# A change to a kernel

A Trainium2 kernel in Tile. Each change is traced through the code before it is run; then its result is given, and at the end why.

## The inputs

From the reference program:

~~~python
D_MODEL = 1024
BATCH = 1
SEQ = 1024
DEPTH = 1
CHUNK = 64
Q_BLOCK = 128
PLE_DIM = 256
ROPE_THETA = 10000.0
DA_HEADS = 4
DA_QK_DIM = 64
DA_V_DIM = 128
DA_QK_W = DA_HEADS * 2 * DA_QK_DIM
DA_V_W = DA_HEADS * DA_V_DIM
ML_HEADS = 4
ML_DIM = 128
ML_W = ML_HEADS * ML_DIM
ML_CONV = 4
D_FF = 2816
FF_CONV = 3
EPS = 1e-6
IN_SIZES = (DA_QK_W, DA_QK_W, DA_V_W, 2 * ML_W, ML_W, ML_W, 2 * ML_HEADS, D_MODEL, D_MODEL)
N_IN = DA_QK_W * 2 + DA_V_W + 2 * ML_W + ML_W + ML_W + 2 * ML_HEADS + 2 * D_MODEL
kernel_name = "diffattn_mlstm_gated_hybrid_block"
_first_inputs = setup_inputs
_narrow_inputs = setup_inputs
~~~

The reference program's inputs, by name, type and shape:

~~~text
x: float32 [1, 1024, 1024]
p: float32 [1, 1, 1024, 256]
norm1_g: float32 [1, 1024]
w_in: float32 [1, 1024, 5640]
b_if: float32 [1, 8]
conv_m_w: float32 [1, 4, 1024]
lam_q1: float32 [1, 64]
lam_k1: float32 [1, 64]
lam_q2: float32 [1, 64]
lam_k2: float32 [1, 64]
da_norm_g: float32 [1, 128]
ml_norm_g: float32 [1, 128]
w_ya: float32 [1, 512, 1024]
w_yb: float32 [1, 512, 1024]
w_o: float32 [1, 1024, 1024]
norm2_g: float32 [1, 1024]
w_up: float32 [1, 1024, 5632]
conv_f_w: float32 [1, 3, 2816]
conv_f_b: float32 [1, 2816]
w_down: float32 [1, 2816, 1024]
w_ple: float32 [1, 256, 1024]
w_pg: float32 [1, 1024, 1024]
final_g: float32 [1024]
~~~

## The kernel

This version passes the check below. Parts that the changes do not touch are left out, as marked.

~~~python
import math
from contextlib import ExitStack
import numpy as np
import concourse.bass as bass
import concourse.tile as tile
from concourse import mybir
from concourse._compat import with_exitstack
F32 = mybir.dt.float32
F32R = mybir.dt.float32r
AF = mybir.ActivationFunctionType
ALU = mybir.AluOpType
AX = mybir.AxisListType
PSUM = bass.MemoryType.PSUM
DRAM = bass.MemoryType.DRAM
P = 128
D = 1024
S = 1024
HALF = 512
KD = D // P
NTB = S // P
H = 4
CHUNK = 64
PLE = 256
D_FF = 2816
NFF = D_FF // P
# ... lines 26 to 28 left out
NEG = -3.0e38
MASKED = -1.0e30
T_Q, T_K, T_VA, T_QM, T_KM, T_VM, T_OM, T_GA, T_GB = 0, 4, 8, 12, 16, 20, 24, 28, 36
_VEC_COLS = {}
_vec_n = 0
for _name, _w in (
    ("g1", KD), ("g2", KD), ("gf", KD),
    ("cm", 8 * 4), ("cf", NFF * 3), ("cb", NFF),
    ("gda", 1), ("gml", 1), ("bi", 1), ("bf", 1),
):
    _VEC_COLS[_name] = (_vec_n, _vec_n + _w)
    _vec_n += _w
N_VEC = _vec_n
@with_exitstack
def block_kernel(ctx: ExitStack, tc: tile.TileContext, a: dict, out: bass.AP):
    nc = tc.nc
    PE, ACT, DVE, POOL, SP = nc.tensor, nc.scalar, nc.vector, nc.gpsimd, nc.sync
    cst = ctx.enter_context(tc.tile_pool(name="cst", bufs=1))
    wp = ctx.enter_context(tc.tile_pool(name="wp", bufs=3))
# ... lines 48 to 59 stand in the diff
    ident = cst.tile([P, P], F32, tag="ident", name="ident")
    SP.dma_start(out=ident, in_=a["ident"])
    ones = cst.tile([P, P], F32, tag="ones", name="ones")
    DVE.memset(ones, 1.0)
    mhalf = cst.tile([P, NTB], F32, tag="mhalf", name="mhalf")
    DVE.memset(mhalf, -0.5)
# ... lines 66 to 75 stand in the diff
            (lo_eng or DVE).tensor_tensor(out=lo, in0=src, in1=hi.bitcast(F32), op=ALU.subtract)
        else:
            ACT.activation(out=hi, in_=src, func=AF.Copy, scale=scale)
            DVE.scalar_tensor_tensor(
                out=lo, in0=src, scalar=scale, in1=hi.bitcast(F32), op0=ALU.mult, op1=ALU.subtract)
    def load_w(dram, nk, cols=P, lo_eng=None):
        pieces = []
        k0 = 0
        while k0 < nk:
            n = min(4, nk - k0)
            wf = wp.tile([P, 4, P], F32, tag="wf", name="wf")
            wh = wp.tile([P, 4, P], F32R, tag="wh", name="wh")
            wl = wp.tile([P, 4, P], F32R, tag="wl", name="wl")
            SP.dma_start(out=wf[:, :n, :cols], in_=dram[:, k0:k0 + n, :])
            split(wh[:, :n, :cols], wl[:, :n, :cols], wf[:, :n, :cols], lo_eng=lo_eng or POOL)
            for k in range(n):
# ... lines 92 to 110 stand in the diff
        for i, tb in enumerate(tbs):
            PE.matmul(pcol[:, i:i + 1], ss[:, i * P:(i + 1) * P], ones[:, 0:1], start=True, stop=True)
        ms = cst.tile([P, NTB], F32, tag="rms_ms", name="ms")
        DVE.tensor_scalar(out=ms[:, :n], in0=pcol[:, :n], scalar1=1.0 / D, scalar2=EPS, op0=ALU.mult, op1=ALU.add)
        POOL.tensor_tensor(out=dst[:, tbs[0]:tbs[0] + n], in0=ms[:, :n], in1=mhalf[:, :n], op=ALU.pow)
    def rms_bcast(cols, tbs, dst, name):
        for q in range(0, len(tbs), 4):
            pbc = mid(f"pbc_{name}")
            for i, tb in enumerate(tbs[q:q + 4]):
                dg = cst.tile([P, P], F32, tag="rms_dg", name="dg", bufs=2)
                DVE.tensor_scalar(out=dg, in0=ident, scalar1=cols[:, tb:tb + 1], scalar2=None, op0=ALU.mult)
                PE.matmul(pbc[:, i * P:(i + 1) * P], ones, dg, start=True, stop=True)
            n = len(tbs[q:q + 4])
            ACT.activation(out=dst[:, q * P:(q + n) * P], in_=pbc[:, :n * P], func=AF.Copy)
    def sumsq(ss, src, first, pool, n=S):
        if first:
            ACT.activation(out=ss, in_=src, func=AF.Square)
        else:
            sq = pool.tile([P, n], F32, tag="sq", name="sq")
            ACT.activation(out=sq, in_=src, func=AF.Square)
            POOL.tensor_tensor(out=ss, in0=ss, in1=sq, op=ALU.add)
    ALL_TB = list(range(NTB))
    rstd = cst.tile([P, S], F32, tag="rstd", name="rstd1")
    rcol = cst.tile([P, NTB], F32, tag="rcol", name="rcol")
    first = {t: load_w(a["w_in"][t], KD, lo_eng=DVE) for t in (T_Q,)}
    xg = []
    with tc.tile_pool(name="ld", bufs=3) as ld:
        ss = ld.tile([P, S], F32, tag="ss", name="ss1", bufs=1)
        for k in range(KD):
            xt = ld.tile([P, S], F32, tag="xt", name="xt", bufs=6)
            SP.dma_start(out=xt, in_=a["xT"][k * P:(k + 1) * P, :])
            hi = xp.tile([P, S], F32R, tag="X", name="xh")
            lo = xp.tile([P, S], F32R, tag="X", name="xl")
            DVE.tensor_scalar(out=hi, in0=xt, scalar1=v("g1", k), scalar2=None, op0=ALU.mult)
            DVE.scalar_tensor_tensor(out=lo, in0=xt, scalar=v("g1", k), in1=hi.bitcast(F32),
                                     op0=ALU.mult, op1=ALU.subtract)
            sumsq(ss, xt, k == 0, ld)
# ... lines 148 to 201 stand in the diff
        PE.transpose(pr[0:32, P:2 * P], gcf[:, 32:64], ident)
        ig, fx = rows[0], rows[1]
        DVE.tensor_scalar(out=ig, in0=pr[0:32, 0:P], scalar1=v("bi")[0:32], scalar2=None, op0=ALU.add)
        DVE.tensor_scalar(out=fx, in0=pr[0:32, P:2 * P], scalar1=v("bf")[0:32], scalar2=None, op0=ALU.add)
        y, z, z2, pz = rows[2:6]
        DVE.scalar_tensor_tensor(out=y, in0=fx, scalar=-1.0, in1=fx, op0=ALU.mult, op1=ALU.max)
        ACT.activation(out=y, in_=y, func=AF.Exp, scale=-1.0)
        DVE.tensor_scalar(out=z, in0=y, scalar1=2.0, scalar2=None, op0=ALU.add)
        DVE.reciprocal(out=z, in_=z)
        DVE.tensor_tensor(out=z, in0=z, in1=y, op=ALU.mult)
        DVE.tensor_tensor(out=z2, in0=z, in1=z, op=ALU.mult)
        DVE.tensor_scalar(out=pz, in0=z2, scalar1=1.0 / 15.0, scalar2=None, op0=ALU.mult)
        for d in (13, 11, 9, 7, 5, 3):
            DVE.scalar_tensor_tensor(out=pz, in0=pz, scalar=1.0 / d, in1=z2, op0=ALU.add, op1=ALU.mult)
        DVE.scalar_tensor_tensor(out=pz, in0=pz, scalar=1.0, in1=z, op0=ALU.add, op1=ALU.mult)
        DVE.tensor_scalar(out=fx, in0=fx, scalar1=0.0, scalar2=None, op0=ALU.min)
        DVE.scalar_tensor_tensor(out=fx, in0=pz, scalar=-2.0, in1=fx, op0=ALU.mult, op1=ALU.add)
        b, u, ml = rows[2], rows[0], rows[3]
        DVE.tensor_tensor_scan(out=b, data0=ones[0:32, :], data1=fx, initial=0.0, op0=ALU.mult, op1=ALU.add)
        DVE.tensor_tensor(out=u, in0=ig, in1=b, op=ALU.subtract)
        DVE.tensor_tensor_scan(out=ml, data0=u, data1=u, initial=NEG, op0=ALU.max, op1=ALU.max)
# ... lines 223 to 231 stand in the diff
                out=mp[:, h * 8 + 1:h * 8 + 8], data0=el[:, h * 8:h * 8 + 7],
# ... lines 233 to 239 stand in the diff
        DVE.tensor_tensor(out=bm, in0=b, in1=nm_, op=ALU.subtract)
        ACT.activation(out=wi, in_=nm_, func=AF.Exp, bias=mpc)
        ACT.activation(out=em, in_=bm, func=AF.Exp, scale=-1.0)
        ACT.activation(out=wk, in_=u, func=AF.Exp, bias=nm_[:, P - 1:P])
        SP.dma_start(out=bc_d[0], in_=nm_)
        SP.dma_start(out=bc_d[1], in_=wi)
        pt = mid("pt")
        for i, r in enumerate((u, wk, em)):
            PE.transpose(pt[:, i * 32:(i + 1) * 32], r, ident[0:32, 0:32])
        ACT.activation(out=mg.rearrange("p a b -> p (a b)"), in_=pt[:, 0:96], func=AF.Copy)
# ... lines 250 to 256 stand in the diff
        SP.dma_start(out=sc_, in_=a["lam"].partition_broadcast(P))
        tab_c = at.tile([P, S], F32, tag="tabc", name="tab_c")
        tab_s = at.tile([P, S], F32, tag="tabs", name="tab_s")
        SP.dma_start(out=tab_c, in_=a["rope_c"])
        SP.dma_start(out=tab_s, in_=a["rope_s"])
        lp = at.tile([P, 2, 64], F32, tag="oh", name="lp", bufs=2)
        lr = at.tile([P, 2], F32, tag="lr", name="lr")
        lv = sc_.rearrange("p (m two d) -> p m two d", m=2, two=2)
        DVE.tensor_tensor(out=lp, in0=lv[:, :, 0, :], in1=lv[:, :, 1, :], op=ALU.mult)
        DVE.tensor_reduce(out=lr, in_=lp, axis=AX.X, op=ALU.add)
        ACT.activation(out=lr, in_=lr, func=AF.Exp)
# ... lines 268 to 340 stand in the diff
                    pt = mid("pt")
                    for j in range(j0, j1):
                        PE.transpose(pt[:, (j - j0) * P:(j - j0 + 1) * P], es[0][:, j * P:(j + 1) * P], ident)
                    ACT.activation(out=wT[:, j0 * P:j1 * P], in_=pt[:, :(j1 - j0) * P], func=AF.Copy)
                pav = mid("pav")
                for j in range(qb + 1):
                    PE.matmul(pav[:, :P], wT[:, j * P:(j + 1) * P], va[:, j, :], start=(j == 0), stop=(j == qb))
                oh = at.tile([P, P], F32, tag="oh", name="oh", bufs=2)
                DVE.tensor_scalar(out=oh, in0=pav[:, :P], scalar1=rr[:, 0:1], scalar2=None, op0=ALU.mult)
                s2 = at.tile([P, 1], F32, tag="s2", name="s2", bufs=3)
                osq = at.tile([P, P], F32, tag="osq", name="osq", bufs=2)
                ACT.activation(out=osq, in_=oh, func=AF.Square, accum_out=s2)
                DVE.tensor_scalar(out=s2, in0=s2, scalar1=1.0 / P, scalar2=EPS, op0=ALU.mult, op1=ALU.add)
                rn = at.tile([P, 1], F32, tag="rn", name="rn", bufs=3)
                POOL.tensor_tensor(out=rn, in0=s2, in1=mhalf[:, 0:1], op=ALU.pow)
# ... lines 356 to 366 stand in the diff
    yp = yp_ctx.enter_context(tc.tile_pool(name="yp", bufs=16))
    ao_hl = []
    for h in range(H):
        hi = yp.tile([P, S], F32R, tag="y", name="aoh")
        lo = yp.tile([P, S], F32R, tag="y", name="aol")
        split(hi, lo, aos[h])
        ao_hl.append((hi, lo))
# ... lines 374 to 410 stand in the diff
            dec = mw.tile([P, NTB], F32, tag="dec", name="dec", bufs=2)
            DVE.tensor_copy(out=dec, in_=wb.rearrange("p (c t) -> p c t", c=NTB)[:, :, P - 1])
            POOL.tensor_tensor(out=wb, in0=wb, in1=qT, op=ALU.mult)
            xb = work("xb")
            SP.dma_start(out=xb, in_=bc_d[0, g, :].rearrange("c t -> (c t)").partition_broadcast(P))
            xv = xb.rearrange("p (c t) -> p c t", c=NTB)
            POOL.tensor_tensor(out=xv, in0=xv, in1=mask.unsqueeze(1).to_broadcast([P, NTB, P]), op=ALU.add)
# ... lines 418 to 439 stand in the diff
                cs = slice(c * P, (c + 1) * P)
                pn = mid("pn")
                PE.matmul(pn[:, :P + 1], xb[:, cs], v1[:, c, :], start=True, stop=(c == 0))
                if c:
                    PE.matmul(pn[:, :P + 1], wb[:, cs], C, start=False, stop=True)
                ACT.activation(out=num[:, c, :], in_=pn[:, :P + 1], func=AF.Copy)
# ... lines 446 to 452 stand in the diff
                        DVE.scalar_tensor_tensor(out=Cn, in0=C, scalar=dec[:, c:c + 1], in1=pc[:, :P + 1],
                                                 op0=ALU.mult, op1=ALU.add)
                    C = Cn
            def col(name):
                return mw.tile([P, NTB], F32, tag=name, name=name, bufs=2)
            rd, mu, var = col("rd"), col("mu"), col("var")
            DVE.scalar_tensor_tensor(out=rd, in0=num[:, :, P], scalar=-1.0, in1=num[:, :, P], op0=ALU.mult, op1=ALU.max)
            DVE.tensor_tensor(out=rd, in0=rd, in1=mg[:, 2, g], op=ALU.max)
            DVE.reciprocal(out=rd, in_=rd)
            DVE.tensor_reduce(out=mu, in_=num[:, :, 0:P], axis=AX.X, op=ALU.add)
            DVE.tensor_scalar(out=mu, in0=mu, scalar1=-1.0 / P, scalar2=None, op0=ALU.mult)
            DVE.tensor_tensor(out=num[:, :, 0:P], in0=num[:, :, 0:P],
# ... lines 465 to 523 stand in the diff
        for h in range(KD):
            SP.dma_start(out=a["dbg"][h], in_=ya[h])
    xr = ctx.enter_context(tc.tile_pool(name="xr", bufs=8))
    hp = ctx.enter_context(tc.tile_pool(name="hp", bufs=16))
    x1, h2 = [], []
    with tc.tile_pool(name="n2", bufs=2) as n2:
        ss = n2.tile([P, S], F32, tag="ss", name="ss2", bufs=1)
# ... lines 531 to 544 stand in the diff
        rms_bcast(rcol, ALL_TB, rstd, "n2")
    with tc.tile_pool(name="ff", bufs=2) as ff:
        f0 = 0
# ... lines 548 to 580 stand in the diff
        hi = hp.tile([P, S], F32R, tag="h", name="x2h")
        lo = hp.tile([P, S], F32R, tag="h", name="x2l")
        split(hi, lo, x1[j])
        x2.append((hi, lo))
    with tc.tile_pool(name="fin", bufs=2) as fp:
        for k in range(PLE // P):
            t = xp.tile([P, S], F32, tag="X", name="pf")
            SP.dma_start(out=t, in_=a["pT"][k * P:(k + 1) * P, :])
            hi = xp.tile([P, S], F32R, tag="X", name="ph")
            lo = xp.tile([P, S], F32R, tag="X", name="pl")
            split(hi, lo, t)
            ph.append((hi, lo))
        for half in range(2):
            hs = slice(half * HALF, (half + 1) * HALF)
            tbs = ALL_TB[half * 4:half * 4 + 4]
            ss = fp.tile([P, HALF], F32, tag="ss", name="ss3", bufs=1)
# ... lines 597 to 609 stand in the diff
            rb = fp.tile([P, HALF], F32, tag="rb", name="rb")
            rms_bcast(rcol, tbs, rb, f"n3{half}")
            for j in range(KD):
                DVE.scalar_tensor_tensor(out=x1[j][:, hs], in0=x1[j][:, hs], scalar=v("gf", j), in1=rb,
                                         op0=ALU.mult, op1=ALU.mult)
                SP.dma_start(out=out[j * P:(j + 1) * P, hs], in_=x1[j][:, hs])
    ps_ctx.close()
def _tiles(w, order=None):
    k, n = w.shape
# ... lines 619 to 621 left out
def _layout(inp):
    f = {k: np.asarray(x) for k, x in inp.items()}
# ... lines 624 to 630 left out
    def put(name, arr):
        lo, hi = _VEC_COLS[name]
# ... lines 633 to 643 left out
    s_ = np.arange(P)
# ... lines 645 to 655 left out
        "w_ya": _tiles(f["w_ya"][0]),
        "w_yb": _tiles(f["w_yb"][0]),
        "w_o": _tiles(f["w_o"][0]),
        "w_up": _tiles(f["w_up"][0]),
        "w_down": _tiles(f["w_down"][0]),
# ... lines 661 to 677 left out
~~~

## The check

Each version is built for the chip and then run in the instruction-level simulator with its race detector on. The run must end, and the outputs must be finite and agree with the reference within bounds. A version can fail by a data race, a semaphore race, a deadlock, NaN or inf, wrong values, a read of memory that it has not written, or a refusal by the build. The simulator fills memory that was never written with NaN and refuses most reads of bytes that still belong to an earlier tile. Tile gives a tile its slot at its first write; tiles of one tag take their slots in the order in which the code first writes them, while other ready work may be reordered; a deadlock over slots is found when the kernel is built.

## Change 1, to the kernel above

~~~diff
--- before.py
+++ after.py
@@ -48,12 +48,11 @@
     xp = ctx.enter_context(tc.tile_pool(name="xp", bufs=16))
     ps_ctx = ExitStack()
     pools = {}
-    def psum_phase(tag, nbig, nmid):
+    def psum_phase(tag, **bufs):
         ps_ctx.close()
-        pools["big"] = ps_ctx.enter_context(tc.tile_pool(name=f"pb{tag}", bufs=nbig, space=PSUM))
-        if nmid:
-            pools["mid"] = ps_ctx.enter_context(tc.tile_pool(name=f"pm{tag}", bufs=nmid, space=PSUM))
-    psum_phase("a", 3, 2)
+        for kind, n in bufs.items():
+            pools[kind] = ps_ctx.enter_context(tc.tile_pool(name=f"ps_{kind}_{tag}", bufs=n, space=PSUM))
+    psum_phase("a", acc=2, mid=2, big=2)
     drp = ctx.enter_context(tc.tile_pool(name="drp", bufs=1, space=DRAM))
     vec = cst.tile([P, N_VEC], F32, tag="vec", name="vec")
     SP.dma_start(out=vec, in_=a["vecs"])
@@ -66,10 +65,14 @@
     def v(name, i=0, n=1):
         lo = _VEC_COLS[name][0] + i
         return vec[:, lo:lo + n]
+    def acc(name):
+        return pools["acc"].tile([P, HALF], F32, tag="acc", name=name)
+    def mid(name):
+        return pools["mid"].tile([P, HALF], F32, tag="mid", name=name)
     def big(name):
         return pools["big"].tile([P, S], F32, tag="big", name=name)
-    def mid(name):
-        return pools["mid"].tile([P, HALF], F32, tag="mid", name=name)
+    def half_slice(half):
+        return slice(half * HALF, (half + 1) * HALF)
     def split(hi, lo, src, scale=None, lo_eng=None):
         if scale is None:
             ACT.activation(out=hi, in_=src, func=AF.Copy)
@@ -92,19 +95,20 @@
                 pieces.append((wh[:, k, :cols], wl[:, k, :cols]))
             k0 += n
         return pieces
-    def gemm(ps, w, rhs, halves=(0, 1)):
-        for half in halves:
-            gemm_to(ps, half, w, rhs, half)
-    def gemm_to(ps, dst_half, w, rhs, half):
+    def gemm_half(w, rhs, half, name):
         n = len(w)
-        o = ps[:, dst_half * HALF:(dst_half + 1) * HALF]
-        c = slice(half * HALF, (half + 1) * HALF)
+        ps = acc(name)
+        c = half_slice(half)
         for k in range(n):
             wh, wl = w[k]
             xh, xl = rhs[k]
-            PE.matmul(o, wh, xh[:, c], start=(k == 0), stop=False)
-            PE.matmul(o, wh, xl[:, c], start=False, stop=False)
-            PE.matmul(o, wl, xh[:, c], start=False, stop=(k == n - 1))
+            PE.matmul(ps, wh, xh[:, c], start=(k == 0), stop=False)
+            PE.matmul(ps, wh, xl[:, c], start=False, stop=False)
+            PE.matmul(ps, wl, xh[:, c], start=False, stop=(k == n - 1))
+        return ps
+    def gemm(w, rhs, name, evict):
+        for half in range(2):
+            evict(half, half_slice(half), gemm_half(w, rhs, half, name))
     def rms_cols(ss, dst, tbs, name):
         pcol = mid(f"pcol_{name}")
         n = len(tbs)
@@ -148,54 +152,52 @@
             xg.append((hi, lo))
         rms_cols(ss, rcol, ALL_TB, "n1")
         rms_bcast(rcol, ALL_TB, rstd, "n1")
-    def z_tile(t, name):
+    def z_tile(t, name, evict):
         w = first.pop(t, None) or load_w(a["w_in"][t], KD)
-        ps = big(name)
-        gemm(ps, w, xg)
-        return ps
-    def tok_tile(t, tmp_pool, tmp_tag, tmp_bufs, pool, tag, width, name, bufs):
-        ps = z_tile(t, f"ps_{name}")
-        fm = tmp_pool.tile([P, S], F32, tag=tmp_tag, name="fm", bufs=tmp_bufs)
-        DVE.tensor_tensor(out=fm, in0=ps, in1=rstd, op=ALU.mult)
+        gemm(w, xg, name, evict)
+    def tok_tile(t, tmp, pool, tag, width, name, bufs):
         tk = pool.tile([P, NTB, width], F32, tag=tag, name=name, bufs=bufs)
-        for q in range(2):
+        def evict(half, c, ps):
+            fm = tmp()
+            DVE.tensor_tensor(out=fm[:, c], in0=ps, in1=rstd[:, c], op=ALU.mult)
             pt = mid("pt")
             for i in range(4):
-                tb = q * 4 + i
-                PE.transpose(pt[:, i * P:(i + 1) * P], fm[:, tb * P:(tb + 1) * P], ident)
+                PE.transpose(pt[:, i * P:(i + 1) * P], fm[:, (half * 4 + i) * P:(half * 4 + i + 1) * P], ident)
             ACT.activation(
-                out=tk[:, q * 4:(q + 1) * 4, 0:P],
+                out=tk[:, half * 4:half * 4 + 4, 0:P],
                 in_=pt.rearrange("p (a b) -> p a b", a=4), func=AF.Copy)
+        z_tile(t, f"ps_{name}", evict)
         return tk
     mg = cst.tile([P, 3, 32], F32, tag="mg", name="mg")
     bc_d = drp.tile([2, 32, P], F32, tag="bc_d", name="bc_d")
-    def mlstm_gates(gp, at):
-        wgf = gp.tile([P, KD, 8], F32, tag="wgf", name="wgf")
+    def mlstm_gates(at):
+        wgf = at.tile([P, KD, 8], F32, tag="oh", name="wgf", bufs=2)
         SP.dma_start(out=wgf, in_=a["w_g"])
-        wg = at.tile([P, S], F32R, tag="qk", name="wg", bufs=7)
+        wg = at.tile([P, S], F32R, tag="qk", name="wg", bufs=NQK)
         POOL.memset(wg.bitcast(F32), 0.0)
         wg = wg.rearrange("p (k c) -> p k c", k=KD)
         split(wg[:, :, 0:8], wg[:, :, 8:16], wgf)
-        pgt = big("pg")
+        g16 = at.tile([16, S], F32, tag="raw", name="g16", bufs=2)
         for half in range(2):
-            c = slice(half * HALF, (half + 1) * HALF)
+            c = half_slice(half)
+            pgt = acc("pg")
             for k in range(KD):
-                PE.matmul(pgt[:, c], wg[:, k, :], xg[k][0][:, c], start=(k == 0), stop=False)
-                PE.matmul(pgt[:, c], wg[:, k, :], xg[k][1][:, c], start=False, stop=(k == KD - 1))
-        g16 = at.tile([16, S], F32, tag="raw", name="g16", bufs=2)
-        ACT.activation(out=g16, in_=pgt[0:16, :], func=AF.Copy)
+                PE.matmul(pgt, wg[:, k, :], xg[k][0][:, c], start=(k == 0), stop=False)
+                PE.matmul(pgt, wg[:, k, :], xg[k][1][:, c], start=False, stop=(k == KD - 1))
+            ACT.activation(out=g16[:, c], in_=pgt[0:16, :], func=AF.Copy)
         pg = mid("pgT")
         for tb in range(NTB):
             PE.transpose(pg[:, tb * 16:(tb + 1) * 16], g16[:, tb * P:(tb + 1) * P], ident[0:16, 0:16])
         gl = at.tile([P, NTB, 8], F32, tag="osq", name="gl", bufs=2)
-        gc = gp.tile([P, 8, NTB], F32, tag="gc", name="gc")
+        gc = at.tile([P, 8, NTB], F32, tag="oh", name="gc", bufs=2)
         pgv = pg[:, :NTB * 16].rearrange("p (t g) -> p t g", t=NTB)
         ACT.activation(out=gl, in_=pgv[:, :, 8:16], func=AF.Copy)
         DVE.tensor_tensor(out=gl, in0=pgv[:, :, 0:8], in1=gl, op=ALU.add)
         DVE.tensor_tensor(
             out=gc, in0=gl.rearrange("p t g -> p g t"),
             in1=rcol.unsqueeze(1).to_broadcast([P, 8, NTB]), op=ALU.mult)
-        rows = [gp.tile([32, P], F32, tag=f"row{i}", name=f"row{i}") for i in range(6)]
+        rows_t = at.tile([32, S], F32, tag="sw", name="rows", bufs=1)
+        rows = [rows_t[:, i * P:(i + 1) * P] for i in range(6)]
         gcf = gc.rearrange("p g t -> p (g t)")
         pr = mid("pr")
         PE.transpose(pr[0:32, 0:P], gcf[:, 0:32], ident)
@@ -223,9 +225,9 @@
         pl = mid("pl")
         PE.transpose(pl[0:1, 0:32], ml[:, P - 1:P], ident[0:32, 0:32])
         PE.transpose(pl[0:1, 32:64], b[:, P - 1:P], ident[0:32, 0:32])
-        el = gp.tile([1, 64], F32, tag="el", name="el")
+        el = at.tile([1, 64], F32, tag="osq", name="el", bufs=2)
         DVE.tensor_copy(out=el, in_=pl[0:1, 0:64])
-        mp = gp.tile([1, 32], F32, tag="mp", name="mp")
+        mp = at.tile([1, 32], F32, tag="osq", name="mp", bufs=2)
         DVE.memset(mp, 0.0)
         for h in range(H):
             DVE.tensor_tensor_scan(
@@ -233,7 +235,7 @@
                 data1=el[:, 32 + h * 8:32 + h * 8 + 7], initial=0.0, op0=ALU.max, op1=ALU.add)
         pc = mid("pc")
         PE.matmul(pc[0:32, 0:1], mp, ones[0:1, 0:1], start=True, stop=True)
-        mpc = gp.tile([32, 1], F32, tag="mpc", name="mpc")
+        mpc = at.tile([32, 1], F32, tag="cc", name="mpc", bufs=3)
         DVE.tensor_copy(out=mpc, in_=pc[0:32, 0:1])
         nm_, bm, wi, em, wk = rows[4], rows[5], rows[1], rows[5], rows[2]
         DVE.tensor_scalar(out=nm_, in0=ml, scalar1=mpc, scalar2=-1.0, op0=ALU.max, op1=ALU.mult)
@@ -250,7 +252,8 @@
     vmp_ctx = ExitStack()
     vmp = vmp_ctx.enter_context(tc.tile_pool(name="vmp", bufs=4, side="right"))
     aop_ctx = ExitStack()
-    aop = aop_ctx.enter_context(tc.tile_pool(name="aop", bufs=4, side="right"))
+    aop = aop_ctx.enter_context(tc.tile_pool(name="aop", bufs=5, side="right"))
+    NQK = 9
     aos = []
     with tc.tile_pool(name="att", bufs=1) as at:
         sc_ = at.tile([P, 256], F32, tag="raw", name="lamv", bufs=2)
@@ -268,73 +271,91 @@
         neglam = at.tile([P, 1], F32, tag="neglam", name="neglam")
         DVE.tensor_tensor(out=neglam, in0=lr[:, 1:2], in1=lr[:, 0:1], op=ALU.subtract)
         DVE.tensor_scalar(out=neglam, in0=neglam, scalar1=-LAM_INIT, scalar2=None, op0=ALU.add)
-        def rope_tile(t, name, scale):
-            ps = z_tile(t, f"ps_{name}")
-            raw = at.tile([P, S], F32, tag="raw", name="raw", bufs=2)
-            DVE.scalar_tensor_tensor(out=raw, in0=ps, scalar=scale, in1=rstd, op0=ALU.mult, op1=ALU.mult)
-            sw = at.tile([P, S], F32, tag="sw", name="sw", bufs=1)
-            for g in range(4):
-                o = g ^ 1
-                SP.dma_start(out=sw[g * 32:(g + 1) * 32, :], in_=raw[o * 32:(o + 1) * 32, :])
-            POOL.tensor_tensor(out=raw, in0=raw, in1=tab_c, op=ALU.mult)
-            DVE.tensor_tensor(out=sw, in0=sw, in1=tab_s, op=ALU.mult)
-            DVE.tensor_tensor(out=raw, in0=raw, in1=sw, op=ALU.add)
-            return raw
+        def raw_tile(name="raw"):
+            return at.tile([P, S], F32, tag="raw", name=name, bufs=2)
         UP, DN = slice(0, 64), slice(64, 128)
         def qk_tile(name):
-            return at.tile([P, S], F32R, tag="qk", name=name, bufs=7)
+            return at.tile([P, S], F32R, tag="qk", name=name, bufs=NQK)
+        def rope_evict(scale, split_parts):
+            raw = raw_tile()
+            sw = at.tile([P, S], F32, tag="sw", name="sw", bufs=1)
+            def evict(half, c, ps):
+                r = raw[:, c]
+                DVE.scalar_tensor_tensor(out=r, in0=ps, scalar=scale, in1=rstd[:, c], op0=ALU.mult, op1=ALU.mult)
+                for g in range(4):
+                    o = g ^ 1
+                    SP.dma_start(out=sw[g * 32:(g + 1) * 32, c], in_=raw[o * 32:(o + 1) * 32, c])
+                POOL.tensor_tensor(out=r, in0=r, in1=tab_c[:, c], op=ALU.mult)
+                DVE.tensor_tensor(out=sw[:, c], in0=sw[:, c], in1=tab_s[:, c], op=ALU.mult)
+                DVE.tensor_tensor(out=r, in0=r, in1=sw[:, c], op=ALU.add)
+                split_parts(raw, c)
+            return evict
         def sub(out, in0, in1, eng=DVE):
             eng.tensor_tensor(out=out, in0=in0, in1=in1.bitcast(F32), op=ALU.subtract)
-        def split_q(rt):
+        def make_q(h):
             q0, q1 = qk_tile("q0"), qk_tile("q1")
-            ACT.activation(out=q0[UP], in_=rt[UP], func=AF.Copy)
-            ACT.activation(out=q1[DN], in_=rt[DN], func=AF.Copy)
-            sub(q0[DN], rt[UP], q0[UP])
-            sub(q1[UP], rt[DN], q1[DN])
+            def parts(rt, c):
+                ACT.activation(out=q0[UP, c], in_=rt[UP, c], func=AF.Copy)
+                ACT.activation(out=q1[DN, c], in_=rt[DN, c], func=AF.Copy)
+                sub(q0[DN, c], rt[UP, c], q0[UP, c])
+                sub(q1[UP, c], rt[DN, c], q1[DN, c])
+            z_tile(T_Q + h, "ps_q", rope_evict(0.125, parts))
             return q0, q1
-        def split_k(rt):
+        def make_k(h):
             k0, k1, kl = qk_tile("k0"), qk_tile("k1"), qk_tile("kl")
-            ACT.activation(out=k0[UP], in_=rt[UP], func=AF.Copy)
-            ACT.activation(out=k1[DN], in_=rt[DN], func=AF.Copy)
-            DVE.tensor_copy(out=k0[DN], in_=k0[UP].bitcast(F32))
-            DVE.tensor_copy(out=k1[UP], in_=k1[DN].bitcast(F32))
-            sub(kl[UP], rt[UP], k0[UP], POOL)
-            sub(kl[DN], rt[DN], k1[DN], POOL)
+            def parts(rt, c):
+                ACT.activation(out=k0[UP, c], in_=rt[UP, c], func=AF.Copy)
+                ACT.activation(out=k1[DN, c], in_=rt[DN, c], func=AF.Copy)
+                DVE.tensor_copy(out=k0[DN, c], in_=k0[UP, c].bitcast(F32))
+                DVE.tensor_copy(out=k1[UP, c], in_=k1[DN, c].bitcast(F32))
+                sub(kl[UP, c], rt[UP, c], k0[UP, c], POOL)
+                sub(kl[DN, c], rt[DN, c], k1[DN, c])
+            z_tile(T_K + h, "ps_k", rope_evict(1.0, parts))
             return (k0, k1), kl
-        for h in range(H):
-            if h == 2:
-                with tc.tile_pool(name="gp", bufs=1) as gp:
-                    mlstm_gates(gp, at)
-            qs = split_q(rope_tile(T_Q + h, "q", 0.125))
-            ks, kl = split_k(rope_tile(T_K + h, "k", 1.0))
-            va = tok_tile(T_VA + h, at, "raw", 2, at, "va", P, "va", 2)
-            aoh = aop.tile([P, S], F32, tag="aoh", name="aoh")
+        def make_va(h):
+            return tok_tile(T_VA + h, raw_tile, aop, "va", P, "va", 5)
+        def attend(h, qs, ks, kl, va):
+            aoh = aop.tile([P, S], F32, tag="va", name="aoh")
             for qb in range(NTB):
                 nk = (qb + 1) * P
-                es = []
+                qc = slice(qb * P, (qb + 1) * P)
                 rs = at.tile([P, 2], F32, tag="rsum", name="rsum", bufs=3)
-                for m in range(2):
-                    ps = big("ps_s")
-                    r = slice(64 * m, 64 * m + 64)
-                    for n0 in range(0, nk, HALF):
-                        n1 = min(nk, n0 + HALF)
-                        qc = slice(qb * P, (qb + 1) * P)
-                        PE.matmul(ps[:, n0:n1], qs[m][:, qc], ks[m][:, n0:n1], start=True, stop=False)
-                        PE.matmul(ps[:, n0:n1], qs[m][r, qc], kl[r, n0:n1], start=False, stop=True)
-                    DVE.memset(ps[0:CHUNK, nk - CHUNK:nk], NEG)
-                    nm = at.tile([P, 1], F32, tag="nmax", name="nmax", bufs=4)
-                    DVE.tensor_reduce(out=nm, in_=ps[:, :nk], axis=AX.X, op=ALU.max, negate=True)
-                    e = at.tile([P, S], F32, tag="e", name=f"e{m}", bufs=4)
-                    ACT.activation(out=e[:, :nk], in_=ps[:, :nk], func=AF.Exp, bias=nm, scale=1.0,
+                nm = at.tile([P, 2], F32, tag="nmax", name="nmax", bufs=3)
+                def scores(o, m, n0, n1):
+                    r = (UP, DN)[m]
+                    PE.matmul(o, qs[m][:, qc], ks[m][:, n0:n1], start=True, stop=False)
+                    PE.matmul(o, qs[m][r, qc], kl[r, n0:n1], start=False, stop=True)
+                def expo(m, e, s_):
+                    ACT.activation(out=e, in_=s_, func=AF.Exp, bias=nm[:, m:m + 1], scale=1.0,
                                    accum_out=rs[:, m:m + 1])
-                    es.append(e)
+                if nk <= HALF:
+                    ps = big("ps_s").rearrange("p (m k) -> p m k", m=2)
+                    for m in range(2):
+                        scores(ps[:, m, 0:nk], m, 0, nk)
+                    DVE.memset(ps[0:CHUNK, :, nk - CHUNK:nk], NEG)
+                    DVE.tensor_reduce(out=nm, in_=ps[:, :, :nk], axis=AX.X, op=ALU.max, negate=True)
+                    et = at.tile([P, S], F32, tag="e", name="e", bufs=4)
+                    es = [et[:, 0:nk], et[:, HALF:HALF + nk]]
+                    for m in range(2):
+                        expo(m, es[m], ps[:, m, :nk])
+                else:
+                    es = []
+                    for m in range(2):
+                        ps = big("ps_s")
+                        for n0 in range(0, nk, HALF):
+                            n1 = min(nk, n0 + HALF)
+                            scores(ps[:, n0:n1], m, n0, n1)
+                        DVE.memset(ps[0:CHUNK, nk - CHUNK:nk], NEG)
+                        DVE.tensor_reduce(out=nm[:, m:m + 1], in_=ps[:, :nk], axis=AX.X, op=ALU.max, negate=True)
+                        et = at.tile([P, S], F32, tag="e", name="e", bufs=4)
+                        expo(m, et[:, :nk], ps[:, :nk])
+                        es.append(et[:, :nk])
                 rr = at.tile([P, 2], F32, tag="rr", name="rr", bufs=3)
                 DVE.reciprocal(out=rr, in_=rs)
                 cc = at.tile([P, 1], F32, tag="cc", name="cc", bufs=3)
                 DVE.scalar_tensor_tensor(out=cc, in0=rs[:, 0:1], scalar=neglam, in1=rr[:, 1:2],
                                          op0=ALU.mult, op1=ALU.mult)
-                DVE.scalar_tensor_tensor(out=es[0][:, :nk], in0=es[1][:, :nk], scalar=cc, in1=es[0][:, :nk],
-                                         op0=ALU.mult, op1=ALU.add)
+                DVE.scalar_tensor_tensor(out=es[0], in0=es[1], scalar=cc, in1=es[0], op0=ALU.mult, op1=ALU.add)
                 wT = at.tile([P, S], F32, tag="wT", name="wT", bufs=2)
                 for j0 in range(0, qb + 1, 4):
                     j1 = min(qb + 1, j0 + 4)
@@ -356,11 +377,21 @@
                 DVE.tensor_scalar(out=oh, in0=oh, scalar1=rn, scalar2=1.0 - LAM_INIT, op0=ALU.mult, op1=ALU.mult)
                 po = mid("po")
                 PE.transpose(po[:, :P], oh, ident)
-                ACT.activation(out=aoh[:, qb * P:(qb + 1) * P], in_=po[:, :P], func=AF.Copy, scale=v("gda"))
+                ACT.activation(out=aoh[:, qc], in_=po[:, :P], func=AF.Copy, scale=v("gda"))
             aos.append(aoh)
+        qk = [(make_q(0), *make_k(0))]
+        vas = [make_va(0)]
+        for h in range(H):
+            if h + 1 < H:
+                qk.append((make_q(h + 1), *make_k(h + 1)))
+            attend(h, *qk[h], vas[h])
+            if h + 1 < H:
+                vas.append(make_va(h + 1))
+            if h == 2:
+                mlstm_gates(at)
         v1s = []
         for h in range(H):
-            v1 = tok_tile(T_VM + h, at, "raw", 2, vmp, "vm", P + 1, "v1", 4)
+            v1 = tok_tile(T_VM + h, raw_tile, vmp, "vm", P + 1, "v1", 4)
             DVE.memset(v1[:, :, P:P + 1], 1.0)
             v1s.append(v1)
     yp_ctx = ExitStack()
@@ -374,37 +405,47 @@
     aop_ctx.close()
     hm_hl = []
     ya = []
-    with tc.tile_pool(name="mw", bufs=9) as mw:
+    with tc.tile_pool(name="mw", bufs=4) as mw:
         mask = mw.tile([P, P], F32, tag="mask", name="mask", bufs=1)
         SP.dma_start(out=mask, in_=a["mask"])
         def work(name, w=S):
             return mw.tile([P, w], F32, tag="m", name=name)
+        def half_tile(name):
+            return mw.tile([P, HALF], F32, tag="sg", name=name, bufs=2)
         def conv_silu(t, name, scale):
-            ps = z_tile(t, f"ps_{name}")
-            zr = work("zr", S + 3)
-            DVE.memset(zr[:, 0:3], 0.0)
-            DVE.tensor_tensor(out=zr[:, 3:], in0=ps, in1=rstd, op=ALU.mult)
-            acc = work("acc")
+            cv = mw.tile([P, S], F32, tag="cv", name="cv", bufs=3)
             i = t - T_QM
-            DVE.tensor_scalar(out=acc, in0=zr[:, 3:], scalar1=v("cm", i * 4 + 3), scalar2=None, op0=ALU.mult)
-            for j in (2, 1, 0):
-                DVE.scalar_tensor_tensor(out=acc, in0=zr[:, j:j + S], scalar=v("cm", i * 4 + j), in1=acc,
-                                         op0=ALU.mult, op1=ALU.add)
-            sg = work("sg")
-            ACT.activation(out=sg, in_=acc, func=AF.Sigmoid)
-            if scale is None:
-                POOL.tensor_tensor(out=acc, in0=acc, in1=sg, op=ALU.mult)
-            else:
-                DVE.scalar_tensor_tensor(out=acc, in0=acc, scalar=scale, in1=sg, op0=ALU.mult, op1=ALU.mult)
-            return acc
-        def gate_sigmoid(t, name, dst):
-            ps = z_tile(t, f"ps_{name}")
-            DVE.tensor_tensor(out=dst, in0=ps, in1=rstd, op=ALU.mult)
-            ACT.activation(out=dst, in_=dst, func=AF.Sigmoid)
+            prev = []
+            def evict(half, c, ps):
+                zr = mw.tile([P, 3 + HALF], F32, tag="zr", name="zr", bufs=2)
+                DVE.tensor_tensor(out=zr[:, 3:], in0=ps, in1=rstd[:, c], op=ALU.mult)
+                if half:
+                    DVE.tensor_copy(out=zr[:, 0:3], in_=prev[0][:, HALF:HALF + 3])
+                prev.append(zr)
+                o = cv[:, c]
+                DVE.tensor_scalar(out=o, in0=zr[:, 3:], scalar1=v("cm", i * 4 + 3), scalar2=None, op0=ALU.mult)
+                for j in (2, 1, 0):
+                    d = 0 if half else 3 - j
+                    DVE.scalar_tensor_tensor(out=o[:, d:], in0=zr[:, j + d:j + HALF], scalar=v("cm", i * 4 + j),
+                                             in1=o[:, d:], op0=ALU.mult, op1=ALU.add)
+                sg = half_tile("sg")
+                ACT.activation(out=sg, in_=o, func=AF.Sigmoid)
+                if scale is None:
+                    POOL.tensor_tensor(out=o, in0=o, in1=sg, op=ALU.mult)
+                else:
+                    DVE.scalar_tensor_tensor(out=o, in0=o, scalar=scale, in1=sg, op0=ALU.mult, op1=ALU.mult)
+            z_tile(t, f"ps_{name}", evict)
+            return cv
+        def gate_sigmoid(t, name, then, tile_of):
+            def evict(half, c, ps):
+                g = tile_of(c)
+                DVE.tensor_tensor(out=g, in0=ps, in1=rstd[:, c], op=ALU.mult)
+                ACT.activation(out=g, in_=g, func=AF.Sigmoid)
+                then(half, c, g)
+            z_tile(t, f"ps_{name}", evict)
         def mlstm_head(h):
             v1 = v1s[h]
-            qT = conv_silu(T_QM + h, "qm", None)
-            kT = conv_silu(T_KM + h, "km", P ** -0.5)
+            qT, kT = qks[h]
             g = slice(h * 8, h * 8 + 8)
             wb = work("wb")
             SP.dma_start(out=wb, in_=bc_d[1, g, :].rearrange("c t -> (c t)").partition_broadcast(P))
@@ -418,22 +459,16 @@
             for c in range(NTB):
                 ACT.activation(out=xv[:, c, :], in_=xv[:, c, :], func=AF.Exp, bias=mg[:, 0, h * 8 + c:h * 8 + c + 1])
             kw = work("kw")
-            for q in range(2):
-                pt = mid("pt")
-                for i in range(4):
-                    c = q * 4 + i
-                    PE.transpose(pt[:, i * P:(i + 1) * P], kT[:, c * P:(c + 1) * P], ident)
-                for i in range(4):
-                    c = q * 4 + i
-                    ACT.activation(out=kw[:, c * P:(c + 1) * P], in_=pt[:, i * P:(i + 1) * P], func=AF.Copy,
-                                   scale=mg[:, 1, h * 8 + c:h * 8 + c + 1])
-                pS = mid("pS")
-                for i in range(4):
-                    c = q * 4 + i
-                    cs = slice(c * P, (c + 1) * P)
-                    PE.matmul(pS[:, i * P:(i + 1) * P], kT[:, cs], qT[:, cs], start=True, stop=True)
-                DVE.tensor_tensor(out=xb[:, q * HALF:(q + 1) * HALF], in0=pS,
-                                  in1=xb[:, q * HALF:(q + 1) * HALF], op=ALU.mult)
+            pS = big("pS")
+            pk = big("pk")
+            for c in range(NTB):
+                cs = slice(c * P, (c + 1) * P)
+                PE.matmul(pS[:, cs], kT[:, cs], qT[:, cs], start=True, stop=True)
+                PE.transpose(pk[:, cs], kT[:, cs], ident)
+            DVE.tensor_tensor(out=xb, in0=pS, in1=xb, op=ALU.mult)
+            DVE.tensor_tensor(
+                out=kw.rearrange("p (c d) -> p c d", c=NTB), in0=pk.rearrange("p (c d) -> p c d", c=NTB),
+                in1=mg[:, 1, g].unsqueeze(2).to_broadcast([P, NTB, P]), op=ALU.mult)
             num = work("num", NTB * (P + 1)).rearrange("p (c e) -> p c e", c=NTB)
             C = None
             for c in range(NTB):
@@ -446,7 +481,7 @@
                 if c < NTB - 1:
                     pc = mid("pc")
                     PE.matmul(pc[:, :P + 1], kw[:, cs], v1[:, c, :], start=True, stop=True)
-                    Cn = mw.tile([P, P + 1], F32, tag="C", name="C", bufs=3)
+                    Cn = mw.tile([P, P + 1], F32, tag="C", name="C", bufs=2)
                     if c == 0:
                         DVE.tensor_copy(out=Cn, in_=pc[:, :P + 1])
                     else:
@@ -465,59 +500,59 @@
                               in1=mu.unsqueeze(2).to_broadcast([P, NTB, P]), op=ALU.add)
             POOL.tensor_tensor(out=num[:, :, 0:P], in0=num[:, :, 0:P],
                                in1=rd.unsqueeze(2).to_broadcast([P, NTB, P]), op=ALU.mult)
-            sq = work("sq").rearrange("p (c e) -> p c e", c=NTB)
-            ACT.activation(out=sq, in_=num[:, :, 0:P], func=AF.Square)
-            DVE.tensor_reduce(out=var, in_=sq, axis=AX.X, op=ALU.add)
+            for c in range(NTB):
+                sq = mw.tile([P, P], F32, tag="sq", name="sq", bufs=1)
+                ACT.activation(out=sq, in_=num[:, c, 0:P], func=AF.Square, accum_out=var[:, c:c + 1])
             DVE.tensor_scalar(out=var, in0=var, scalar1=1.0 / P, scalar2=EPS, op0=ALU.mult, op1=ALU.add)
             POOL.tensor_tensor(out=var, in0=var, in1=mhalf, op=ALU.pow)
             POOL.tensor_tensor(out=num[:, :, 0:P], in0=num[:, :, 0:P],
                                in1=var.unsqueeze(2).to_broadcast([P, NTB, P]), op=ALU.mult)
-            om = work("om")
-            gate_sigmoid(T_OM + h, "om", om)
-            for q in range(2):
+            hi = yp.tile([P, S], F32R, tag="y", name="hmh")
+            lo = yp.tile([P, S], F32R, tag="y", name="hml")
+            def finish(half, c, om):
                 pt = mid("pt")
                 for i in range(4):
-                    PE.transpose(pt[:, i * P:(i + 1) * P], num[:, q * 4 + i, 0:P], ident)
-                hs = slice(q * HALF, (q + 1) * HALF)
-                DVE.scalar_tensor_tensor(out=om[:, hs], in0=pt, scalar=v("gml"), in1=om[:, hs],
-                                         op0=ALU.mult, op1=ALU.mult)
-            hi = yp.tile([P, S], F32R, tag="y", name="hmh")
-            lo = yp.tile([P, S], F32R, tag="y", name="hml")
-            split(hi, lo, om)
+                    PE.transpose(pt[:, i * P:(i + 1) * P], num[:, half * 4 + i, 0:P], ident)
+                DVE.scalar_tensor_tensor(out=om, in0=pt, scalar=v("gml"), in1=om, op0=ALU.mult, op1=ALU.mult)
+                split(hi[:, c], lo[:, c], om)
+            gate_sigmoid(T_OM + h, "om", finish, lambda c: half_tile("om"))
             hm_hl.append((hi, lo))
         def y_a(j):
-            w = load_w(a["w_ya"][j], 4)
-            ps = big("ps_ya")
-            gemm(ps, w, ao_hl)
             t = yp.tile([P, S], F32, tag="y", name="ya")
-            ACT.activation(out=t, in_=ps, func=AF.Copy)
+            gemm(load_w(a["w_ya"][j], 4), ao_hl, "ps_ya",
+                 lambda half, c, ps: ACT.activation(out=t[:, c], in_=ps, func=AF.Copy))
             ya.append(t)
+        def make_qk(h):
+            return conv_silu(T_QM + h, "qm", None), conv_silu(T_KM + h, "km", P ** -0.5)
+        qks = [make_qk(0)]
         mlstm_head(0)
         for j in range(KD):
             y_a(j)
         for h in range(1, H):
+            qks.append(make_qk(h))
             mlstm_head(h)
         for j in range(KD):
-            t = work("sga")
-            gate_sigmoid(T_GA + j, "ga", t)
-            POOL.tensor_tensor(out=ya[j], in0=ya[j], in1=t, op=ALU.mult)
+            gate_sigmoid(
+                T_GA + j, "ga",
+                lambda half, c, g: POOL.tensor_tensor(out=ya[j][:, c], in0=ya[j][:, c], in1=g, op=ALU.mult),
+                lambda c: half_tile("sga"))
     vmp_ctx.close()
     merged = []
     with tc.tile_pool(name="cp", bufs=8) as cp:
         sgb = []
         for j in range(KD):
             t = cp.tile([P, S], F32, tag="sgb", name="sgb")
-            gate_sigmoid(T_GB + j, "gb", t)
+            gate_sigmoid(T_GB + j, "gb", lambda half, c, g: None, lambda c: t[:, c])
             sgb.append(t)
+        psum_phase("c", acc=6, mid=2)
         for j in range(KD):
-            w = load_w(a["w_yb"][j], 4)
-            ps = big("ps_yb")
-            gemm(ps, w, hm_hl)
-            DVE.tensor_tensor(out=sgb[j], in0=ps, in1=sgb[j], op=ALU.mult)
-            POOL.tensor_tensor(out=ya[j], in0=sgb[j], in1=ya[j], op=ALU.add)
             hi = xp.tile([P, S], F32R, tag="X", name="mh")
             lo = xp.tile([P, S], F32R, tag="X", name="ml")
-            split(hi, lo, ya[j])
+            def evict(half, c, ps):
+                DVE.tensor_tensor(out=sgb[j][:, c], in0=ps, in1=sgb[j][:, c], op=ALU.mult)
+                DVE.tensor_tensor(out=ya[j][:, c], in0=sgb[j][:, c], in1=ya[j][:, c], op=ALU.add)
+                split(hi[:, c], lo[:, c], ya[j][:, c])
+            gemm(load_w(a["w_yb"][j], 4), hm_hl, "ps_yb", evict)
             merged.append((hi, lo))
     yp_ctx.close()
     if "dbg" in a:
@@ -531,14 +566,13 @@
         for j in range(KD):
             t = xr.tile([P, S], F32, tag="x1", name="x1")
             SP.dma_start(out=t, in_=a["xT"][j * P:(j + 1) * P, :])
-            w = load_w(a["w_o"][j], KD)
-            ps = big("ps_o")
-            gemm(ps, w, merged)
-            DVE.tensor_tensor(out=t, in0=ps, in1=t, op=ALU.add)
             hi = hp.tile([P, S], F32R, tag="h", name="h2h")
             lo = hp.tile([P, S], F32R, tag="h", name="h2l")
-            split(hi, lo, t, scale=v("g2", j))
-            sumsq(ss, t, j == 0, n2)
+            def evict(half, c, ps):
+                DVE.tensor_tensor(out=t[:, c], in0=ps, in1=t[:, c], op=ALU.add)
+                split(hi[:, c], lo[:, c], t[:, c], scale=v("g2", j))
+                sumsq(ss[:, c], t[:, c], j == 0, n2, HALF)
+            gemm(load_w(a["w_o"][j], KD), merged, "ps_o", evict)
             x1.append(t)
             h2.append((hi, lo))
         rms_cols(ss, rcol, ALL_TB, "n2")
@@ -548,33 +582,34 @@
         for gn in FF_GROUPS:
             gated = []
             for t in range(f0, f0 + gn):
-                w = load_w(a["w_up"][t], KD)
-                pa = big("ps_a")
-                gemm(pa, w, h2)
-                ar = ff.tile([P, S + 2], F32, tag="ar", name="ar", bufs=1)
-                DVE.memset(ar[:, 0:2], 0.0)
-                DVE.tensor_tensor(out=ar[:, 2:], in0=pa, in1=rstd, op=ALU.mult)
                 ac = ff.tile([P, S], F32, tag="ac", name="ac")
-                DVE.tensor_scalar(out=ac, in0=ar[:, 2:], scalar1=v("cf", t * 3 + 2), scalar2=v("cb", t),
-                                  op0=ALU.mult, op1=ALU.add)
-                for j in (1, 0):
-                    DVE.scalar_tensor_tensor(out=ac, in0=ar[:, j:j + S], scalar=v("cf", t * 3 + j), in1=ac,
-                                             op0=ALU.mult, op1=ALU.add)
-                ACT.activation(out=ac, in_=ac, func=AF.Gelu_apprx_tanh)
-                POOL.tensor_tensor(out=ac, in0=ac, in1=rstd, op=ALU.mult)
-                w = load_w(a["w_up"][NFF + t], KD)
-                pgt = big("ps_g")
-                gemm(pgt, w, h2)
-                DVE.tensor_tensor(out=ac, in0=pgt, in1=ac, op=ALU.mult)
+                prev = []
+                def evict_a(half, c, ps):
+                    ar = ff.tile([P, 2 + HALF], F32, tag="ar", name="ar")
+                    DVE.tensor_tensor(out=ar[:, 2:], in0=ps, in1=rstd[:, c], op=ALU.mult)
+                    if half:
+                        DVE.tensor_copy(out=ar[:, 0:2], in_=prev[0][:, HALF:HALF + 2])
+                    prev.append(ar)
+                    o = ac[:, c]
+                    DVE.tensor_scalar(out=o, in0=ar[:, 2:], scalar1=v("cf", t * 3 + 2), scalar2=v("cb", t),
+                                      op0=ALU.mult, op1=ALU.add)
+                    for j in (1, 0):
+                        d = 0 if half else 2 - j
+                        DVE.scalar_tensor_tensor(out=o[:, d:], in0=ar[:, j + d:j + HALF], scalar=v("cf", t * 3 + j),
+                                                 in1=o[:, d:], op0=ALU.mult, op1=ALU.add)
+                    ACT.activation(out=o, in_=o, func=AF.Gelu_apprx_tanh)
+                    POOL.tensor_tensor(out=o, in0=o, in1=rstd[:, c], op=ALU.mult)
+                gemm(load_w(a["w_up"][t], KD), h2, "ps_a", evict_a)
                 hi = xp.tile([P, S], F32R, tag="X", name="gh")
                 lo = xp.tile([P, S], F32R, tag="X", name="gl")
-                split(hi, lo, ac)
+                def evict_g(half, c, ps):
+                    DVE.tensor_tensor(out=ac[:, c], in0=ps, in1=ac[:, c], op=ALU.mult)
+                    split(hi[:, c], lo[:, c], ac[:, c])
+                gemm(load_w(a["w_up"][NFF + t], KD), h2, "ps_g", evict_g)
                 gated.append((hi, lo))
             for j in range(KD):
-                w = load_w(a["w_down"][j][:, f0:f0 + gn, :], gn)
-                ps = big("ps_d")
-                gemm(ps, w, gated)
-                DVE.tensor_tensor(out=x1[j], in0=ps, in1=x1[j], op=ALU.add)
+                gemm(load_w(a["w_down"][j][:, f0:f0 + gn, :], gn), gated, "ps_d",
+                     lambda half, c, ps: DVE.tensor_tensor(out=x1[j][:, c], in0=ps, in1=x1[j][:, c], op=ALU.add))
             f0 += gn
     x2, ph = [], []
     for j in range(KD):
@@ -597,13 +632,11 @@
             for j in range(KD):
                 wple = load_w(a["w_ple"][j], PLE // P, lo_eng=DVE)
                 wpg = load_w(a["w_pg"][j], KD, lo_eng=DVE)
-                pp = big("ps_p")
-                gemm(pp, wple, ph, halves=(half,))
-                gemm_to(pp, 1 - half, wpg, x2, half)
+                pg = gemm_half(wpg, x2, half, "ps_pg")
                 sg = fp.tile([P, HALF], F32, tag="sg", name="sgp")
-                oc = slice((1 - half) * HALF, (2 - half) * HALF)
-                ACT.activation(out=sg, in_=pp[:, oc], func=AF.Sigmoid)
-                DVE.tensor_tensor(out=sg, in0=pp[:, hs], in1=sg, op=ALU.mult)
+                ACT.activation(out=sg, in_=pg, func=AF.Sigmoid)
+                pp = gemm_half(wple, ph, half, "ps_p")
+                DVE.tensor_tensor(out=sg, in0=pp, in1=sg, op=ALU.mult)
                 POOL.tensor_tensor(out=x1[j][:, hs], in0=x1[j][:, hs], in1=sg, op=ALU.add)
                 sumsq(ss, x1[j][:, hs], j == 0, fp, HALF)
             rms_cols(ss, rcol, tbs, f"n3{half}")
~~~

### Trace

1. Hunks in order.
   - `psum_phase` becomes keyword driven: acc 2, mid 2, big 2.
   - New helpers `acc` ([128,512], one bank) and `half_slice`. `gemm` becomes half by half with an `evict` callback.
   - `tok_tile` and `z_tile` take callbacks. `mlstm_gates` moves its small tiles from pool `gp` to tags `oh`, `osq`, `cc`, `sw`, `raw`.
   - `aop` goes to 5 slots under tag `va`, shared by `va` and `aoh`. `qk` goes from 7 to 9 slots.
   - Rope and q/k splitting work per half; `attend` packs both maps into one `big` tile for nk ≤ 512. Heads are pipelined.
   - `mw`: tag `m` goes from 9 to 4, with new tags `cv` 3, `zr` 2, `sg` 2, `sq` 1; `C` 2. Convolutions run per half. `pS` and `pk` use `big`.
   - `y_a`, gates, `w_yb`, `w_o`, FF and the PLE tail evict per half. Phase "c" has acc 6, mid 2.

2. PSUM space. Before: 3·2 + 2 = 8 banks. Phase a: 2 + 2 + 2·2 = 8. Phase c: 6 + 2 = 8. After phase c no printed line calls `big`. This fits.

3. SBUF in the attention phase, bytes per partition with 32-byte rounding.
   - `xp` 65536, `wp` 9·2048 = 18432, `vmp` 4·4128 = 16512, `aop` 5·4096 = 20480, `cst` about 7232.
   - `att`: qk 36864, e 16384, raw 8192, wT 8192, tables 8192, sw 4096, oh and osq 2048, small tiles 640; that is 84608.
   - Sum 212800, against about 208 KiB.
   - The old `mw` phase came to the same level: 65536 + 18432 + 16512 + 7232 + `yp` 65536 + (9·4128 + 512 + 3·544 + 256 = 39552) = 212800, and that built.
   - The new `mw`: 16512 + 12288 + 4160 + 4096 + 1088 + 512 + 512 + 256 = 39424, below 39552. Space closes on the printed tiles.

4. Does the convolution read unwritten columns, now that the memset of `zr[:, 0:3]` is gone? In half 0, `d = 3 - j`. For j=2 it reads `zr[:, 3:514]` into `o[:, 1:]`, 511 each. For j=0 it reads `zr[:, 3:512]` into `o[:, 3:]`, 509 each. Column 3 is the first read and is written. In half 1, `prev[0][:, HALF:HALF + 3]` covers 512..514, the last three samples. FF: j=1 reads `ar[:, 2:513]`, j=0 reads `ar[:, 2:512]`, and the carry is 512..513. All bytes are written.

5. Packed scores. Map m lies in bank m of the `big` tile, so each `start=True` clears only its own bank. The Trainium skill's PSUM page says the zero region is the 2 KiB bank across the written quadrants. The memset `ps[0:CHUNK, :, nk - CHUNK:nk]` masks both maps, and the reduction over X yields [128,2]. For qb=3, nk=512, `es[1] = et[:, 512:1024]`, in range. The values hold.

6. `qk` slots: head 0 takes 5 and head 1 takes 5, against 9. The tenth, `kl` of head 1, waits for a head 0 tile, freed by `attend(0)`. Does `attend(0)` need anything held by that wait? It uses e, wT, oh, `big`, `mid` and `aoh`, and neither `acc` nor `raw`; its `va` came earlier. So it proceeds and frees the slot.

7. `aop`: va0, aoh0, va1, aoh1, va2 fill five slots; aoh2 takes va0's after attend(0), va3 takes va1's, aoh3 takes va2's. `mlstm_gates`: `mp` in `osq` waits for `gl`, which is read by the `gc` line before it. `rows_t` uses 768 of 1024 columns, and nothing after it requests `sw`. No cycle.

8. Tag `y`, with `bufs=16` unchanged. First writes in code order: `ao_hl` 4·2 = 8, then `hmh`, `hml` of head 0 = 2, then `ya` for j = 0..7. Slots used after ya5: 8 + 2 + 6 = 16, which is full. ya6 must wait for a release.

9. Who can release? `hm_hl` is read by the `w_yb` loop much later, and `ya` by the gates and merge. The `ao_hl` tiles are read by every `y_a(j)`, through `gemm(load_w(a["w_ya"][j], 4), ao_hl, ...)`, so their last reader is j=7. Thus ya6's first write waits for j=7's matmuls.

10. Can j=7's matmuls run while ya6 is unwritten? In the old code j=6 filled one `big` tile and j=7 another, of three, so its matmuls finished, `ao_hl` was released, and both copies followed. Now j=6 produces two `acc` tiles, half 0 and half 1. Each is read only by `ACT.activation(out=t[:, c], in_=ps, func=AF.Copy)`, whose `t` is ya6 and has no slot. Both `acc` slots (`acc=2`) stay held. j=7 half 0 needs an `acc` slot for its first matmul.

11. Does anything open the ring? ya6 copies wait for a `y` slot. That needs j=7's matmuls, they need an `acc` slot, and that needs the ya6 copies. `psum_phase("c", acc=6, ...)` comes only after this region. Later work such as `make_qk(1)` also takes `acc` tiles, but in order after j=7, so it cannot intervene. Reordering other ready work frees neither tag, and the `hm` pair precedes ya0 in tag order. The cycle is closed on every schedule.

12. Remaining places. `cv` (3): kT of head 1 waits for head 0's reads, which are independent of it. Tag `m`: wb, xb, kw, num are exactly four per head. Callbacks run inside their own iteration, so the late-bound `j` and `t` are right. Phase c with 6 acc tiles does not repeat the cycle: merged tiles use `xp`, 16 slots for 8 pairs, once `xg` is done.

13. Weighing. Space, shapes, column coverage and the other rings close. The ya6/ya7 ring between 16 `y` slots and 2 `acc` banks is certain and would be found when the kernel is built, before any value is computed. The forecast is a deadlock.

Verdict before the run: it deadlocks (chance of passing: 4 in 100).

### Result

The version deadlocked.

~~~text
DeadlockException: Deadlock detected!
Tile ya_3830 (needed by I-3850, InstActivation from kernel.py::523) is waiting for a slot of tag 'y' of pool 'yp' (bufs=16); all of that tag's slots are held by aoh_3222, aoh_3226, aoh_3230, aoh_3234, aol_3223, aol_3227, aol_3231, aol_3235, hmh_3534, hml_3535, ya_3620, ya_3655, ya_3690, ya_3725, ya_3760, ya_3795.
Tile ps_ya_3872 (needed by I-3873, InstMatmult from kernel.py::105) is waiting for a slot of tag 'acc' of pool 'ps_acc_a' (bufs=2); all of that tag's slots are held by ps_ya_3837, ps_ya_3851.
Tile wh_3984 (needed by I-3987, InstActivation from kernel.py::78) is waiting for a slot of tag 'wh' (without tag= or offset=, a tile's tag is its name) of pool 'wp' (bufs=3); all of that tag's slots are held by wh_3867, wh_3902, wh_3908.
Tile wf_4198 (needed by I-4201, InstDMACopy from kernel.py::92) is waiting for a slot of tag 'wf' (without tag= or offset=, a tile's tag is its name) of pool 'wp' (bufs=3); all of that tag's slots are held by wf_3983, wf_3989, wf_4192.
If the tiles on a line above must be live at the same time, raise bufs= for their tag or give some of them another tag.
  line 707, in kernel: with tile.TileContext(nc) as tc:
~~~

## Why change 1 failed

Another version passed the same check. Against the failing version:

~~~diff
--- before.py
+++ after.py
@@ -525,9 +525,9 @@
         def make_qk(h):
             return conv_silu(T_QM + h, "qm", None), conv_silu(T_KM + h, "km", P ** -0.5)
         qks = [make_qk(0)]
-        mlstm_head(0)
         for j in range(KD):
             y_a(j)
+        mlstm_head(0)
         for h in range(1, H):
             qks.append(make_qk(h))
             mlstm_head(h)
~~~

Tag `y` of pool `yp` has 16 slots. In code order its first writes are the eight `ao_hl` tiles, then `hmh` and `hml` from `mlstm_head(0)`, then the `ya` tiles, so the sixth `ya` takes slot 16. The message lists exactly those holders: eight `aoh`/`aol`, `hmh`, `hml`, six `ya`.

The seventh `ya` is first written by the ACT copy in `y_a`'s lambda, which waits for a slot. Only the `ao_hl` tiles could free one, and their last reader is the eighth `y_a`'s gemm. The seventh call's two half results fill both `acc` slots (`ps_ya_3837`, `ps_ya_3851`), and those are released only by the copies that are waiting. The eighth call's first matmul, I-3873, therefore gets no `acc` slot. The `wh` and `wf` lines are weight loads queued behind the same ring.

Before the change each call used one whole `big` tile, of three, so the eighth gemm could run with the seventh result uncopied.

The repair runs the `y_a` loop before `mlstm_head(0)`. Then 8 + 8 = 16 tiles fit, every copy proceeds, `ao_hl` is released, and `hmh`/`hml` follow. This cures the ring. The deciding rule, slots granted at first write in code order per tag, is the stated build rule; the holders come from the message.

On a chip. The build stops while the instructions are being ordered, so no program exists and nothing reaches a chip.

The trace in hindsight. Steps 8 to 11 decided it: 8 + 2 + 6 = 16 `y` slots, the seventh `ya` stalled, two `acc` slots held, the eighth gemm blocked. The message names the same holders and the same two waits. Step 10's account of the old `big` tiles, one each for j=6 and j=7 out of three, agrees with the removed lines.

Step 12 holds in "`cv` (3): kT of head 1 waits for head 0's reads": head 0 takes two slots, qT of head 1 takes the third, and kT of head 1 needs a fourth, so the wait is right and covers only kT. Step 1 is wrong in one detail: no `gp` tile moves to tag `raw`; `g16` already had that tag before the change. 

Step 3's sums rest on tiles that are all printed in the listing or the diff. The passing version settles the doubts over space, `qk`, `aop` and `m`, whose lines the repair leaves alone.

To carry over. When a change splits one PSUM result into several tiles of a smaller ring, recount how many results can wait uncopied while the destination tag is full, and check whether the reader that would free that tag needs the same ring.
